# A change to a kernel

A Trainium2 kernel in raw Bass. Each change is traced through the code before it is run; then its result is given, and at the end why.

## The inputs

From the reference program:

~~~python
D_MODEL = 2048
BATCH = 1
SEQ = 256
DEPTH = 1
HEAD_DIM = 128
MIX_WIDTH = D_MODEL
N_HEADS = MIX_WIDTH // HEAD_DIM
N_HEADS_MOBA = N_HEADS // 2
N_HEADS_DIL = N_HEADS - N_HEADS_MOBA
W_MOBA = N_HEADS_MOBA * HEAD_DIM
W_DIL = N_HEADS_DIL * HEAD_DIM
QKV_SPLITS = (W_MOBA, 2 * W_MOBA, 3 * W_MOBA, 3 * W_MOBA + W_DIL, 3 * W_MOBA + 2 * W_DIL)
ROT_DIM = HEAD_DIM // 4
ROPE_THETA = 500000.0
MOBA_BLOCK = 256
MOBA_TOPK = 3
MOBA_QCHUNK = 32
DIL_PAIRS = ((128, 1), (512, 4), (2048, 16))
DIL_BLOCK = 128
D_FF = 4 * D_MODEL
CONV_WIDTH = 3
RMS_EPS = 1e-6
SCALE = HEAD_DIM ** -0.5
NEG = -1e30
kernel_name = 'hymba_moba_dilated_convffn_block'
_drawn_inputs = setup_inputs
def setup_inputs(seed: int = 0) -> dict:
    key = jax.random.key(seed)
    ks = jax.random.split(key, 14)
    f32 = jnp.float32
    def nrm(k, shape, scale):
        return jax.random.normal(k, shape, f32) * scale
    def gain(k, n):
        return 1.0 + 0.02 * jax.random.normal(k, (DEPTH, n), f32)
    return {
        'x': jax.random.normal(ks[0], (BATCH, SEQ, D_MODEL), f32),
        'positions': jnp.broadcast_to(jnp.arange(SEQ, dtype=jnp.int32), (BATCH, SEQ)),
        'attn_pre_g': gain(ks[1], D_MODEL),
        'w_qkv': nrm(ks[2], (DEPTH, D_MODEL, 3 * MIX_WIDTH), D_MODEL ** -0.5),
        'moba_out_g': gain(ks[3], W_MOBA),
        'dil_out_g': gain(ks[4], W_DIL),
        'w_o': nrm(ks[5], (DEPTH, MIX_WIDTH, D_MODEL), MIX_WIDTH ** -0.5),
        'attn_post_g': gain(ks[6], D_MODEL),
        'ffn_pre_g': gain(ks[7], D_MODEL),
        'w_gate': nrm(ks[8], (DEPTH, D_MODEL, D_FF), D_MODEL ** -0.5),
        'w_up': nrm(ks[9], (DEPTH, D_MODEL, D_FF), D_MODEL ** -0.5),
        'conv_w': nrm(ks[10], (DEPTH, CONV_WIDTH, D_FF), CONV_WIDTH ** -0.5),
        'conv_b': nrm(ks[11], (DEPTH, D_FF), 0.01),
        'w_down': nrm(ks[12], (DEPTH, D_FF, D_MODEL), D_FF ** -0.5),
        'ffn_post_g': gain(ks[13], D_MODEL),
    }
def setup_inputs(seed=0):
    import zlib
    import numpy as np
    out = dict(_drawn_inputs(seed))
    spreads = {}
    factors = {'moba_out_g': 17.632,
     'dil_out_g': 16.813,
     'attn_post_g': 3.406,
     'ffn_pre_g': 3.417,
     'conv_b': 24.02,
     'ffn_post_g': 16.659}
    for name, (base, spread) in spreads.items():
        noise = np.random.default_rng([zlib.crc32(name.encode()), seed]).standard_normal(out[name].shape)
        drawn = base * np.exp(spread * noise) if base else spread * noise
        out[name] = __import__('jax').numpy.asarray(drawn.astype(out[name].dtype))
    for name, factor in factors.items():
        out[name] = (out[name] * factor).astype(out[name].dtype)
    return out
~~~

## The kernel

This version passes the check below. Parts that the changes do not touch are left out, as marked.

~~~python
from contextlib import ExitStack
import concourse.bass as bass
from concourse import mybir
ALU = mybir.AluOpType
ACT = mybir.ActivationFunctionType
AX_X = mybir.AxisListType.X
F32 = mybir.dt.float32
F32R = mybir.dt.float32r
I32 = mybir.dt.int32
P = 128
SEQ = 256
D = 2048
DFF = 4 * D
DH = 128
HEADS = D // DH
# ... lines 16 to 18 left out
KT = D // P
FT = DFF // P
CHUNK = 512
CT = CHUNK // P
QUADS = HEADS // CT
CHUNKS_PER_GROUP = GROUP_W // CHUNK
UNIT = 1024
RING = 4
CHUNK_UNITS = KT // 2
QUAD_UNITS = 3 * CHUNK_UNITS
OUT_CHUNKS = D // CHUNK
O_START = QUADS * QUAD_UNITS
O_UNITS = OUT_CHUNKS * CHUNK_UNITS
F_START = O_START + O_UNITS
F_ITERS = DFF // CHUNK
# ... lines 34 to 48 left out
class Chain:
    def __init__(self, eng, sem):
        self.eng, self.sem, self.base, self.n = eng, sem, 0, 0
    def link(self, ins):
        ins.then_inc(self.sem, 1)
# ... lines 54 to 58 left out
    def enter(self, i, first, per_step):
        self.entry = self.base + self.n
        self.base = (i - first) * per_step + self.entry
        self.per_step, self.n = per_step, 0
# ... lines 63 to 69 stand in the diff
        def sb(name, shape, dt=F32):
            return ctx.enter_context(nc.sbuf_tensor(name, shape, dt))
        def sem(name):
            return ctx.enter_context(nc.semaphore(name))
# ... lines 74 to 79 left out
        hT_hi, hT_lo = hT[:, :, 0, :], hT[:, :, 1, :]
# ... lines 81 to 83 left out
        ident = sb("ident", [P, P])
        ones = sb("ones", [P, P])
        diag = sb("diag", [P, TT, P])
        post_g = sb("post_g", [P, D])
        ffn_g = sb("ffn_g", [P, D])
        cols = sb("cols", [P, 3 * KT])
# ... lines 90 to 107 left out
        KIB = 1024
# ... lines 109 to 113 left out
        def place(name, shape, dt=F32, at=None):
            if at is not None:
                plan["at"] = at
            size = 4
            for n in shape[1:]:
                size *= n
            t = nc.alloc_sbuf_tensor_at(name, shape, dt, offset=arena_at + plan["at"])
            plan["at"] += size
            assert plan["at"] <= ARENA, (name, plan["at"])
            return t
# ... lines 124 to 133 left out
        o_sq = place("o_sq", [P, SEQ])
        sq_sum = [place(f"sq_sum{g}", [P, SEQ]) for g in range(2)]
        shuffled = [place(f"shuffled{s}", [ROT, SEQ]) for s in range(2)]
        mask_t = place("mask_t", [P, 2, KEYS])
        count_t = place("count_t", [P, 2, KEYS])
        row_max = sb("row_max", [P, TT])
# ... lines 140 to 145 stand in the diff
        conv_acc = [place(f"conv_acc{s}", [P, SEQ]) for s in range(2)]
        act_g = place("act_g", [P, CT, SEQ])
        a_hi = [place(f"a_hi{s}", [P, 2, SEQ], F32R) for s in range(2)]
        a_lo = [place(f"a_lo{s}", [P, 2, SEQ], F32R) for s in range(2)]
        trash = place("trash", [P, TT, D], at=0)
        y_out = place("y_out", [P, TT, D], at=0)
        square_out = place("square_out", [P, TT * OUT_CHUNKS, CHUNK])
        angle = place("angle", [ROT, SEQ], at=48 * KIB)
# ... lines 154 to 160 stand in the diff
        Q_BANK, K_BANK, V_BANK, S_BANK, O_BANK = 0, 2, 4, 6, 7
# ... lines 162 to 173 stand in the diff
        s_used = sem("unit_used")
        s_xT = sem("resid_transposed")
        s_hT_hi = sem("hT_hi_ready")
        s_hT_lo = sem("hT_lo_ready")
# ... lines 178 to 193 left out
        s_rope = sem("rope_done")
        s_score = sem("scores_ready")
        s_max = sem("row_max_ready")
# ... lines 197 to 225 left out
        s_dve = sem("dve_steps")
        s_pool = sem("pool_steps")
        HALF = CHUNK_UNITS // 2
        o_units = ([(c, kp) for c in range(OUT_CHUNKS) for kp in range(HALF)]
# ... lines 230 to 237 stand in the diff
            return i * QUAD_UNITS + CHUNK_UNITS
        def k_done(i):
            return i * QUAD_UNITS + 2 * CHUNK_UNITS
        def v_done(i):
            return i * QUAD_UNITS + 3 * CHUNK_UNITS
        def y_done(c):
            return O_START + o_last[c] + 1
        def gate_done(i):
            return i * F_UNITS + (F_START + CHUNK_UNITS)
# ... lines 247 to 252 stand in the diff
        o_rows = w_o.rearrange("(k p) n -> p k n", p=P)
        gate_rows = w_gate.rearrange("(k p) n -> p k n", p=P)
# ... lines 255 to 258 left out
        def _(sp):
            def load(rnd, s, src, parts):
                wait_from(sp, s_lo, 4 * rnd + s - 3)
                dst = stage[s][:, :].rearrange("p (a n) -> p a n", a=parts)
                sp.dma_start(dst, src).then_inc(s_stage[s], 16)
# ... lines 264 to 277 stand in the diff
                sp.dma_start(cols[:, KT:2 * KT], ffn_pre_g).then_inc(s_const, 16)
                sp.dma_start(cols[:, 2 * KT:3 * KT], moba_dil_g).then_inc(s_const, 16)
# ... lines 280 to 301 stand in the diff
                         down_rows[:, bass.ds(i * 4 + 2 * (n // 4) + n % 2, 1),
                                   (n % 4 // 2) * UNIT:(n % 4 // 2 + 1) * UNIT], 1)
            for t in range(TT):
                for c in (0, 2):
                    sp.wait_ge(s_res, t * OUT_CHUNKS + c + 1)
                    sp.dma_start(out_rows[:, t, c * CHUNK:(c + 1) * CHUNK],
                                 y_out[:, t, c * CHUNK:(c + 1) * CHUNK]).then_inc(s_store, 16)
# ... lines 309 to 316 stand in the diff
            nc.scalar.activation(table_warm[:, :], ones[:, 0:1], ACT.Copy)
            def high_part(rnd, s):
                act.wait_ge(s_stage[s], 16 * (rnd + 1))
                wait_from(act, s_used, 4 * rnd + s - 3)
                nc.scalar.copy(w_hi[s][:, :], stage[s][:, :]).then_inc(s_hi, 1)
            def first_high_part():
# ... lines 323 to 330 stand in the diff
                                         ACT.Copy, scale=cols[:, gain + k:gain + k + 1]).then_inc(s_hT_hi, 1)
            def residual_sumsq(t, c):
                cs = slice(c * CHUNK, (c + 1) * CHUNK)
                nc.scalar.activation(trash[:, t, cs], resid[:, t, cs], ACT.Square,
                                     accum_out=x_sumsq[:, t, c:c + 1]).then_inc(s_sumsq, 1)
            def attend(i, n, at):
                for h in range(CT):
                    g = i * CT + (h - CT)
                    if n == at[h] + 4:
                        act.wait_ge(s_max, g + 1)
# ... lines 341 to 343 left out
                    if n == at[h] + 7:
                        act.wait_ge(s_pT, g + 1)
                        nc.scalar.copy(pT[:, :], bank[O_BANK][:, 0:KEYS]).then_inc(s_pT_out, 1)
                    if n == at[h] + 8:
                        act.wait_ge(s_pv, g + 1)
                        nc.scalar.copy(oT[:, bass.ds(g, 1), :],
                                       bank[O_BANK][:, 0:SEQ]).then_inc(s_o_out, 1)
# ... lines 351 to 353 left out
            def v_rows(i):
                act.wait_ge(s_used, v_done(i))
                for t in range(TT):
                    nc.scalar.activation(V[:, t, :], bank[V_BANK + t][:, :], ACT.Copy,
                                         scale=rms_row[:, t:t + 1]).then_inc(s_v_out, 1)
            def mix_high(half):
# ... lines 360 to 371 stand in the diff
                            high_part(0, 1)
                            high_part(0, 2)
                        if 1 <= n < KT // 2:
# ... lines 375 to 384 stand in the diff
                        continue
                    high_part(i * (QUAD_UNITS // RING) + n // RING, n % RING)
# ... lines 387 to 389 left out
                    if isinstance(i, int) and n in (10, 14):
# ... lines 391 to 424 left out
            def gate_cross_out(i, n):
# ... lines 426 to 431 left out
                nc.scalar.copy(gate_cross[j % 2][:, :],
                               bank[GATE_BANKS[j]][:, SEQ:2 * SEQ]).then_inc(s_gate_cross, 1)
            def up_cross_out(i, n):
# ... lines 435 to 440 left out
                nc.scalar.copy(up_cross[j % 2][:, :],
                               bank[UP_BANKS[j]][:, SEQ:2 * SEQ]).then_inc(s_up_cross, 1)
            def ffn_gelu(i, n):
# ... lines 444 to 447 left out
                act.wait_ge(s_conv, i * CT + j + 1)
                nc.scalar.activation(act_g[:, j, :], conv_acc[j % 2][:, :],
# ... lines 450 to 456 stand in the diff
                    high_parts_ahead(n + 2, n + 3)
                if n > KT // 2 + 1:
# ... lines 459 to 474 left out
            def down(i):
                for n in range(D_UNITS):
                    if n % 4 == 0:
                        kk = n // 4
# ... lines 479 to 482 left out
                        nc.scalar.copy(a_hi[kk][:, :, :],
                                       aT[:, bass.ds(i * 4 + 2 * kk, 2), :]).then_inc(s_a_hi, 1)
# ... lines 485 to 506 left out
        def _(pool):
            chain = Chain(pool, s_pool)
            nc.gpsimd.memset(ones[:, :], 1.0).then_inc(s_ones, 1)
# ... lines 510 to 557 left out
            def scale_gelu(i, j):
                pool.wait_ge(s_gelu, i * CT + j + 1)
                nc.gpsimd.tensor_tensor(act_g[:, j, :], act_g[:, j, :], rms_bc[:, :],
                                        ALU.mult).then_inc(s_gelu_rms, 1)
# ... lines 562 to 568 left out
        def _(dve):
            chain = Chain(dve, s_dve)
            def low_part(rnd, s):
                dve.wait_ge(s_hi, 4 * rnd + s + 1)
                wait_from(dve, s_used, 4 * rnd + s - 3)
                nc.vector.tensor_tensor(w_lo[s][:, :], stage[s][:, :], w_hi[s][:, :].bitcast(F32),
                                        ALU.subtract).then_inc(s_lo, 1)
            def first_low_part():
                dve.wait_ge(s_hi_first, 1)
                nc.vector.tensor_tensor(w_lo[0][:, 0:CHUNK], stage[0][:, 0:CHUNK],
                                        w_hi[0][:, 0:CHUNK].bitcast(F32), ALU.subtract).then_inc(s_lo_first, 1)
# ... lines 580 to 589 stand in the diff
                        op0=ALU.mult, op1=ALU.subtract).then_inc(s_hT_lo, 1)
            def add_up(parts, t0=0, t1=TT):
                chain.link(nc.vector.tensor_reduce(sumsq[:, t0:t1], parts[:, t0:t1, :], AX_X, ALU.add))
                chain.settle()
            def mean_square_of(t):
                nc.vector.tensor_scalar(var[:, t:t + 1], sumsq[:, t:t + 1], 1.0 / D, EPS,
                                        ALU.mult, ALU.add).then_inc(s_var, 1)
            def mean_square(width):
                nc.vector.tensor_scalar(var[:, :], sumsq[:, :], 1.0 / width, EPS,
                                        ALU.mult, ALU.add).then_inc(s_var, 1)
            def diagonals(k, factor=rms_row):
                dve.wait_ge(s_rms, k + 1)
                for t in range(TT):
                    nc.vector.tensor_scalar(diag[:, t, :], ident[:, :], factor[:, t:t + 1], None,
                                            ALU.mult).then_inc(s_diag, 1)
# ... lines 605 to 611 stand in the diff
                chain.settle()
                chain.link(nc.vector.tensor_scalar(angle[:, :], turns[:, :], rope_c[:, 0:1], None, ALU.mult))
                chain.settle()
                chain.link(nc.vector.tensor_scalar(turns[:, :], angle[:, :], 0.15915494309189535, ROUND_MAGIC,
                                                   ALU.mult, ALU.add))
# ... lines 617 to 624 left out
            def sine_inputs():
# ... lines 626 to 630 left out
                nc.vector.tensor_scalar(cos_arg[:, :], cos_arg[:, :], -1.0, 1.5707963267948966,
                                        ALU.mult, ALU.add).then_inc(s_angle, 1)
            def sign_sines():
                dve.wait_ge(s_sin, 2)
                nc.vector.tensor_scalar(rope_sin[:, :], rope_sin[:, :], rope_c[:, 1:2], None,
                                        ALU.mult).then_inc(s_table, 1)
            def attend(i, n, at, group):
                for h in range(CT):
                    g = i * CT + (h - CT)
                    if n == at[h] + 4:
# ... lines 641 to 648 left out
                        nc.vector.tensor_scalar(neg_max[:, :], row_max[:, :], -SCALE, None,
                                                ALU.mult).then_inc(s_max, 1)
                    if n == at[h] + 5:
# ... lines 652 to 662 left out
                        for t, (a, b) in enumerate(((0, P), (P, KEYS))):
                            nc.vector.tensor_scalar(probs[:, a:b], probs[:, a:b], rden[:, t:t + 1], None,
                                                    ALU.mult).then_inc(s_prob, 1)
            def take_head(i, part, h):
                t, b, done, left = ((qT, Q_BANK, q_done, s_q_out), (kT, K_BANK, k_done, s_k_out))[part]
                dve.wait_ge(s_used, done(i))
                wait_from(dve, s_score, i * CT + (h - CT + 1)
                          if not (isinstance(i, int) and i == 0) else 0)
                nc.vector.tensor_tensor(t[:, h, :], bank[b + h // 2][:, (h % 2) * SEQ:(h % 2 + 1) * SEQ],
                                        rms_bc[:, :], ALU.mult).then_inc(left, 1)
                dve.wait_ge(left, i * CT + h + 1)
                idx = i * (2 * CT) + part * CT + h
                wait_from(dve, s_rope, idx - 1 if not (isinstance(i, int) and i == 0 and part == 0 and h < 2)
                          else 0)
# ... lines 677 to 683 stand in the diff
                                        ALU.mult, ALU.add).then_inc(s_var, 1)
            def mix_heads(half):
                for k in range(half * CT, (half + 1) * CT):
                    nc.vector.scalar_tensor_tensor(out=oT[:, k, :], in0=oT[:, k, :],
                                                   scalar=cols[:, 2 * KT + k:2 * KT + k + 1],
                                                   in1=group_bc[:, :], op0=ALU.mult,
                                                   op1=ALU.mult).then_inc(s_mix, 1)
            def mix_low(half):
                dve.wait_ge(s_mix_hi, half + 1)
                sl = slice(half * CT, (half + 1) * CT)
                nc.vector.tensor_tensor(mixT_lo[:, sl, :], oT[:, sl, :], mixT_hi[:, sl, :].bitcast(F32),
                                        ALU.subtract).then_inc(s_mix_lo, 1)
            def quad(i):
                first = isinstance(i, int) and i == 0
# ... lines 698 to 704 stand in the diff
                    if first and n == 0:
                        first_low_part()
                    if first and n == 1:
                        low_part(0, 1)
                        low_part(0, 2)
                    if first and 1 <= n < KT // 2:
                        low_part((n + 2) // RING, (n + 2) % RING)
                    if not first or n > KT // 2 + 1:
                        low_part(i * (QUAD_UNITS // RING) + n // RING, n % RING)
                    if first and n == 4:
                        angles()
                    if first and n == 6:
# ... lines 717 to 731 stand in the diff
                        group_stats(0)
                        diagonals(1, group_row)
                    if last and n in (7, 10):
                        mix_heads((n - 7) // 3)
                    if last and n in (10, 14):
                        mix_low((n - 10) // 4)
# ... lines 738 to 744 stand in the diff
            quad(0)
            dve.wait_ge(s_const, 16 * 5)
            with dve.Fori(1, QUADS - 1) as i:
                chain.enter(i, 1, 6 * CT)
                quad(i)
            chain.leave(QUADS - 2)
            quad(QUADS - 1)
            def take_y(c, t, k):
# ... lines 753 to 767 stand in the diff
                if m in (GROUP_AT + 6, GROUP_AT + 7):
                    mix_low(m - GROUP_AT - 4)
# ... lines 770 to 773 left out
            def add_y(c, t, a=0, b=CHUNK):
                cs = slice(c * CHUNK + a, c * CHUNK + b)
                nc.vector.scalar_tensor_tensor(out=resid[:, t, cs], in0=y_gain[:, t, cs],
                                               scalar=rms_row[:, t:t + 1], in1=resid[:, t, cs],
                                               op0=ALU.mult, op1=ALU.add).then_inc(s_resid, 1)
# ... lines 779 to 798 left out
            def take_gate(i, n):
# ... lines 800 to 822 left out
                nc.vector.scalar_tensor_tensor(out=acc[:, 2:SEQ], in0=gate[:, 0:SEQ - 2], scalar=col(0),
                                               in1=acc[:, 2:SEQ], op0=ALU.mult, op1=ALU.add).then_inc(s_conv, 1)
            def take_up(i, n):
# ... lines 826 to 837 left out
                nc.vector.tensor_tensor(aT[:, bass.ds(f, 1), :], up_sum[:, :],
                                        act_g[:, j, :], ALU.mult).then_inc(s_up_out, 1)
            for n in range(F_UNITS):
                if n < KT // 2:
                    if n == 7:
# ... lines 843 to 850 stand in the diff
                        add_y(1, 1)
                    if n == 1:
# ... lines 853 to 875 left out
            def down(i):
                for n in range(D_UNITS):
                    if n % 4 == 0:
                        kk = n // 4
                        dve.wait_ge(s_a_hi, i * 2 + kk + 1)
                        nc.vector.tensor_tensor(a_lo[kk][:, :, :], aT[:, bass.ds(i * 4 + 2 * kk, 2), :],
                                                a_hi[kk][:, :, :].bitcast(F32), ALU.subtract).then_inc(s_a_lo, 1)
# ... lines 883 to 889 left out
            def take_down(b):
                t, cs = b // OUT_CHUNKS, slice(b % OUT_CHUNKS * CHUNK, (b % OUT_CHUNKS + 1) * CHUNK)
                nc.vector.tensor_tensor(y_out[:, t, cs], bank[b][:, :], ffn_g[:, cs],
                                        ALU.mult).then_inc(s_d_out, 1)
            def finish_rows(t):
# ... lines 895 to 904 left out
                for c in range(OUT_CHUNKS):
                    cs = slice(c * CHUNK, (c + 1) * CHUNK)
# ... lines 907 to 925 stand in the diff
            def broadcast(k, b):
                pe.wait_ge(s_diag, (k + 1) * TT)
                for t in range(TT):
                    ins = nc.tensor.matmul(bank[b][:, t * P:(t + 1) * P], ones[:, :], diag[:, t, :],
                                           start=True, stop=True)
                ins.then_inc(s_bc, 1)
            def column_unit(rnd, s, kp, first_bank, opening=False):
                if not opening:
                    pe.wait_ge(s_lo, 4 * rnd + s + 1)
                for kk in range(2):
                    k = 2 * kp + kk
                    if opening:
                        pe.wait_ge(s_hT_lo, kk + 1)
                        pe.wait_ge((s_lo_first, s_lo)[kk], 1)
                    for j in range(CT):
                        o = bank[first_bank + j // 2][:, (j % 2) * SEQ:(j % 2 + 1) * SEQ]
                        w = slice(kk * CHUNK + j * P, kk * CHUNK + (j + 1) * P)
                        nc.tensor.matmul(o, w_hi[s][:, w], hT_lo[:, k, :], start=(k == 0 and j % 2 == 0),
                                         stop=False, skip_group_check=True)
                        nc.tensor.matmul(o, w_hi[s][:, w], hT_hi[:, k, :], start=False,
                                         stop=False, skip_group_check=True)
# ... lines 947 to 956 stand in the diff
                            nc.tensor.matmul(bank[banks[j]][:, :], w_hi[s][:, w], hT[:, k, :, :],
                                             start=(k == 0), stop=False, skip_group_check=True)
                        for j in range(j0, j0 + 2):
                            w = slice(kk * CHUNK + j * P, kk * CHUNK + (j + 1) * P)
                            ins = nc.tensor.matmul(bank[banks[j]][:, SEQ:2 * SEQ], w_lo[s][:, w],
                                                   hT_hi[:, k, :], start=False, stop=(k == KT - 1),
                                                   skip_group_check=True)
                ins.then_inc(s_used, 1)
            def row_unit(rnd, s, kp, banks, hi, lo, last, tiles=range(TT)):
                pe.wait_ge(s_lo, 4 * rnd + s + 1)
                for kk in range(2):
                    k = 2 * kp + kk
                    w = slice(kk * CHUNK, (kk + 1) * CHUNK)
                    for t in tiles:
# ... lines 971 to 976 left out
                        ins = nc.tensor.matmul(o, hi[:, k, ts], w_hi[s][:, w], start=False, stop=last and kk == 1,
                                               skip_group_check=True)
                if TT - 1 in tiles:
                    ins.then_inc(s_used, 1)
                return ins
            def group_squares(g):
                pe.wait_ge(s_sq_sum, (g + 1) * GROUP_HEADS + 2)
                for t in range(TT):
                    ins = nc.tensor.matmul(bank[O_BANK][:, SSQ_COL + t:SSQ_COL + t + 1],
                                           sq_sum[g][:, t * P:(t + 1) * P], ones[:, 0:1],
                                           start=True, stop=True)
                ins.then_inc(s_ssq, 1)
            def attend(i, n, at):
                for h in range(CT):
# ... lines 991 to 1000 left out
                    if n == at[h] + 5:
                        pe.wait_ge(s_o_out, 2 * g + 2)
                for h in range(CT):
                    g = i * CT + (h - CT)
                    if n == at[h]:
                        pe.wait_ge(s_rope, i * (2 * CT) + (h - CT + 1))
                        o = bank[S_BANK]
                        nc.tensor.matmul(o[:, 0:P], qT[:, h, 0:P], kT[:, h, 0:P], start=True, stop=True)
                        nc.tensor.matmul(o[:, P:KEYS], qT[:, h, P:SEQ], kT[:, h, :], start=True,
                                         stop=True).then_inc(s_score, 1)
                    if n == at[h] + 3:
                        pe.wait_ge(s_prob, 2 * g + 2)
                        for j in range(3):
                            ins = nc.tensor.transpose(bank[O_BANK][:, j * P:(j + 1) * P],
# ... lines 1015 to 1023 stand in the diff
                for n in range(QUAD_UNITS):
                    rnd, s, kp = i * (QUAD_UNITS // RING) + n // RING, n % RING, n % CHUNK_UNITS
                    if first and 0 < n < KT // 2:
                        pe.wait_ge(s_hT_lo, 2 * n + 2)
                    if not first and n == 0:
# ... lines 1029 to 1031 left out
                    if n == 2 * CHUNK_UNITS:
                        if first:
                            pe.wait_ge(s_hT_lo, KT)
                        else:
                            pe.wait_ge(s_v_out, i * TT)
                    if n < 2 * CHUNK_UNITS:
                        column_unit(rnd, s, kp, (Q_BANK, K_BANK)[n // CHUNK_UNITS],
# ... lines 1039 to 1049 stand in the diff
                    if last and n == 2:
                        broadcast(1, O_BANK)
                    if last and n == 3:
                        pe.wait_ge(s_bc_copied, 2)
                    if not first:
# ... lines 1055 to 1064 stand in the diff
            pe.wait_ge(s_mix_lo, 2)
            pe.wait_ge(s_q_out, QUADS * CT)
            for m, (c, kp) in enumerate(o_units[:-HALF]):
                if m == 4:
                    pe.wait_ge(s_k_out, QUADS * CT)
                if m == 8:
                    pe.wait_ge(s_v_out, QUADS * TT)
# ... lines 1072 to 1083 left out
            for t in range(TT):
                for m in range(O_UNITS - HALF, O_UNITS):
                    c, kp = o_units[m]
                    ins = row_unit((O_START + m) // RING, m % RING, kp, 2 * c, mixT_hi, mixT_lo,
                                   m == o_last[c], (t,))
                if t == 0:
                    ins.then_inc(s_y_first, 1)
# ... lines 1091 to 1106 stand in the diff
                    if first and n == CHUNK_UNITS:
                        pe.wait_ge(s_hT_lo, 2 * KT)
                        pe.wait_ge(s_bc_copied, 4)
# ... lines 1110 to 1116 stand in the diff
                        transpose_updated(n + 2)
                    if first and n == 6:
                        broadcast(3, S_BANK)
            ffn(0)
            with pe.Fori(1, F_ITERS) as i:
                ffn(i)
            def down_rows_of(n, t, first, cols=range(2)):
                kk, half, s, k = n // 4, n % 4 // 2, n % RING, n % 2
                ts = slice(t * P, (t + 1) * P)
                for a, w in ((a_lo, w_hi), (a_hi, w_lo), (a_hi, w_hi)):
                    for c in cols:
                        ins = nc.tensor.matmul(
# ... lines 1129 to 1132 left out
            def down(i):
                first = isinstance(i, int) and i == 0
                for n in range(D_UNITS):
                    kk = n // 4
                    if n % 4 == 0:
                        pe.wait_ge(s_a_lo, i * 2 + kk + 1)
# ... lines 1139 to 1143 left out
                    for t in range(TT):
                        ins = down_rows_of(n, t, first)
                    ins.then_inc(s_used, 1)
# ... lines 1147 to 1150 left out
            for n in range(RING):
                pe.wait_ge(s_a_lo, i * 2 + 1)
                pe.wait_ge(s_lo, i * D_UNITS + (D_START + n + 1))
                for t in range(TT):
                    ins = down_rows_of(n, t, False)
                ins.then_inc(s_used, 1)
            for t in range(TT):
                for half in range(2):
                    for c in range(2):
                        for n in (RING + 2 * half, RING + 2 * half + 1):
# ... lines 1161 to 1163 left out
                            ins = down_rows_of(n, t, False, (c,))
                        ins.then_inc(s_down, 1)
# ... lines 1166 to 1180 left out
    return np.eye(P, dtype=np.float32), mask, count.astype(np.float32), rope
def kernel(x, positions, attn_pre_g, w_qkv, moba_out_g, dil_out_g, w_o, attn_post_g,
           ffn_pre_g, w_gate, w_up, conv_w, conv_b, w_down, ffn_post_g):
    import numpy as np
    import concourse.bacc as bacc
    from concourse.bass_utils import run_bass_kernel_spmd
    identity, mask, count, rope = _shape_constants()
# ... lines 1188 to 1193 stand in the diff
        "moba_dil_g": np.concatenate([_columns(moba_out_g), _columns(dil_out_g)], axis=1),
        "w_o": np.asarray(w_o)[0],
        "attn_post_g": np.asarray(attn_post_g),
        "ffn_pre_g": _columns(ffn_pre_g),
        "w_gate": np.asarray(w_gate)[0],
# ... lines 1199 to 1214 left out
~~~

## The check

Each version is built for the chip and then run in the instruction-level simulator with its race detector on. The run must end, and the outputs must be finite and agree with the reference within bounds. A version can fail by a data race, a semaphore race, a deadlock, NaN or inf, wrong values, a read of memory that it has not written, or a refusal by the build. The simulator fills memory that was never written with NaN and refuses most reads of bytes that still belong to an earlier tile. The race detector takes semaphore waits and drains, with what follows from them, as order. Queue order serves between TensorE's matmuls and transposes, except in the row-tile case below; on another engine it does not order a compute instruction's write after an earlier compute instruction's read, whatever the distance. It also counts as data races, when nothing orders them, two engines on one PSUM bank and 32-partition quadrant, reads included; two matmuls from different row tiles of one tiling mode into one bank and quadrant; and two Pool instructions in which different Q7 cores both read or both write the same 16 partitions, the cores being counted from each operand's start partition. A wait on an engine's compute instruction covers its earlier compute instructions. Most reads of SBUF or PSUM bytes last written under another tensor's name are refused, padding included.

## Change 1, to the kernel above

~~~diff
--- before.py
+++ after.py
@@ -63,7 +63,7 @@
     def leave(self, steps):
         assert self.n == self.per_step, (self.n, self.per_step)
         self.base, self.n = self.entry + steps * self.per_step, 0
-def layer_kernel(nc, x, positions, attn_pre_g, w_qkv, moba_dil_g, w_o, attn_post_g, ffn_pre_g,
+def layer_kernel(nc, x, x_cols, positions, attn_pre_g, w_qkv, moba_dil_g, w_o, attn_post_g, ffn_pre_g,
                  w_gate, w_up, conv, w_down, ffn_post_g, identity, score_mask, key_count,
                  rope_cols, out):
     with ExitStack() as ctx:
@@ -140,6 +140,7 @@
         neg_max = sb("neg_max", [P, TT])
         den = sb("den", [P, TT])
         rden = sb("rden", [P, TT])
+        xT = place("xT", [P, KT, SEQ], at=16 * KIB)
         y_gain = place("y_gain", [P, TT, D], at=48 * KIB)
         aT = place("aT", [P, FT, SEQ], at=0)
         gates = [place(f"gate{s}", [P, SEQ]) for s in range(2)]
@@ -154,7 +155,8 @@
         turns = place("turns", [ROT, SEQ])
         cos_arg = place("cos_arg", [ROT, SEQ])
         pos_i = place("pos_i", [ROT, SEQ], I32)
-        X_PARTS, WARM_UP = 4, 10
+        X_PARTS, WARM_UP = 4, 15
+        XT_AT = (0, 2, 4, 8, 12, KT)
         table_warm = sb("table_warm", [P, 1])
         psum = ctx.enter_context(nc.psum_tensor("psum", [P, 8 * CHUNK], F32))
         bank = [psum[:, b * CHUNK:(b + 1) * CHUNK] for b in range(8)]
@@ -162,12 +164,15 @@
         GATE_BANKS, UP_BANKS = (0, 1, 4, 5), (2, 3, 6, 7)
         SSQ_COL = KEYS
         s_x = [sem(f"x_loaded{q}") for q in range(X_PARTS)]
+        s_x_cols = [sem(f"x_columns_loaded{q}") for q in range(len(XT_AT) - 1)]
         s_hi_first = sem("first_w_hi_half_ready")
         s_lo_first = sem("first_w_lo_half_ready")
-        s_boot = sem("boot_consts_loaded")
+        s_boot = sem("first_gains_loaded")
+        s_ident = sem("identity_loaded")
         s_const = sem("consts_loaded")
         s_rope_in = sem("rope_inputs_loaded")
-        s_gain = sem("gain_rows_loaded")
+        s_post_g = sem("post_gain_rows_loaded")
+        s_ffn_g = sem("ffn_gain_rows_loaded")
         s_stage = [sem(f"stage_full{s}") for s in range(RING)]
         s_hi = sem("w_hi_ready")
         s_lo = sem("w_lo_ready")
@@ -230,8 +235,8 @@
                    + [(c, kp) for c in range(OUT_CHUNKS) for kp in range(HALF, CHUNK_UNITS)])
         o_last = {c: max(m for m, (cc, _) in enumerate(o_units) if cc == c) for c in range(OUT_CHUNKS)}
         ATTEND_AT = (0, 4, 8, 12)
-        ATTEND_TAIL = (-4, -1, 2, 4)
-        GROUP_AT = 10
+        ATTEND_TAIL = (-4, -2, 1, 3)
+        GROUP_AT = 9
         LAST_CHUNK_AT = (OUT_CHUNKS - 1) * HALF
         GROUP_B_AT = OUT_CHUNKS * HALF
         def q_done(i):
@@ -247,6 +252,7 @@
         def up_done(i):
             return i * F_UNITS + (F_START + F_UNITS)
         DOWN_DONE = D_START + D_ITERS * D_UNITS
+        x_col_rows = x_cols.rearrange("(k p) t -> p k t", p=P)
         x_rows = x.rearrange("(t p) d -> p t d", p=P)
         out_rows = out.rearrange("(t p) d -> p t d", p=P)
         qkv_rows = w_qkv.rearrange("(k p) n -> p k n", p=P)
@@ -264,14 +270,20 @@
             def load_x(q):
                 cs = slice(q * (D // X_PARTS), (q + 1) * (D // X_PARTS))
                 sp.dma_start(resid[:, :, cs], x_rows[:, :, cs]).then_inc(s_x[q], 16)
+            def load_x_cols(q):
+                ks = slice(XT_AT[q], XT_AT[q + 1])
+                sp.dma_start(xT[:, ks, :], x_col_rows[:, ks, :]).then_inc(s_x_cols[q], 16)
             def load_quad(i):
                 for part in range(3):
                     col = (i // CHUNKS_PER_GROUP) * (3 * GROUP_W) + part * GROUP_W \
                         + (i % CHUNKS_PER_GROUP) * CHUNK
                     for kp in range(CHUNK_UNITS):
                         n = part * CHUNK_UNITS + kp
-                        if isinstance(i, int) and i == 0 and n < X_PARTS:
-                            load_x(n)
+                        if isinstance(i, int) and i == 0:
+                            if n < len(XT_AT) - 1:
+                                load_x_cols(n)
+                            if 6 <= n < 6 + X_PARTS:
+                                load_x(n - 6)
                         load(i * (QUAD_UNITS // RING) + n // RING, n % RING,
                              qkv_rows[:, 2 * kp:2 * kp + 2, bass.ds(col, CHUNK)], 2)
             def load_constants():
@@ -280,22 +292,25 @@
                 sp.dma_start(conv_c[:, :, :], conv).then_inc(s_const, 16)
                 sp.dma_start(mask_t[:, :, :], score_mask.rearrange("g p k -> p g k")).then_inc(s_const, 16)
                 sp.dma_start(count_t[:, :, :], key_count.rearrange("g p k -> p g k")).then_inc(s_const, 16)
-                sp.dma_start(post_g[:, :], attn_post_g.to_broadcast((P, D))).then_inc(s_gain, 16)
-                sp.dma_start(ffn_g[:, :], ffn_post_g.to_broadcast((P, D))).then_inc(s_gain, 16)
             load_quad(0)
             load_constants()
             with sp.Fori(1, QUADS - 1) as i:
                 load_quad(i)
+            sp.dma_start(post_g[:, :], attn_post_g.to_broadcast((P, D))).then_inc(s_post_g, 16)
             load_quad(QUADS - 1)
             for m, (c, kp) in enumerate(o_units):
                 load((O_START + m) // RING, m % RING,
                      o_rows[:, 2 * kp:2 * kp + 2, c * CHUNK:(c + 1) * CHUNK], 2)
-            with sp.Fori(0, F_ITERS) as i:
+            def load_ffn(i):
                 for n in range(F_UNITS):
                     rows = gate_rows if n < CHUNK_UNITS else up_rows
                     kp = n % CHUNK_UNITS
                     load(i * (F_UNITS // RING) + F_START // RING + n // RING, n % RING,
                          rows[:, 2 * kp:2 * kp + 2, bass.ds(i * CHUNK, CHUNK)], 2)
+            load_ffn(0)
+            sp.dma_start(ffn_g[:, :], ffn_post_g.to_broadcast((P, D))).then_inc(s_ffn_g, 16)
+            with sp.Fori(1, F_ITERS) as i:
+                load_ffn(i)
             with sp.Fori(0, D_ITERS) as i:
                 for n in range(D_UNITS):
                     load(i * (D_UNITS // RING) + D_START // RING + n // RING, n % RING,
@@ -309,8 +324,8 @@
             sp.wait_ge(s_store, 16 * OUT_CHUNKS * TT)
         @block.scalar
         def _(act):
-            act.dma_start(ident[:, :], identity).then_inc(s_boot, 16)
             act.dma_start(cols[:, 0:KT], attn_pre_g).then_inc(s_boot, 16)
+            act.dma_start(ident[:, :], identity).then_inc(s_ident, 16)
             act.dma_start(pos_i[:, :], positions.to_broadcast((ROT, SEQ))).then_inc(s_rope_in, 16)
             act.dma_start(rope_c[:, :], rope_cols).then_inc(s_rope_in, 16)
             act.wait_ge(s_ones, 1)
@@ -323,8 +338,15 @@
                 act.wait_ge(s_stage[0], 16)
                 nc.scalar.copy(w_hi[0][:, 0:CHUNK], stage[0][:, 0:CHUNK]).then_inc(s_hi_first, 1)
                 nc.scalar.copy(w_hi[0][:, CHUNK:UNIT], stage[0][:, CHUNK:UNIT]).then_inc(s_hi, 1)
-            def residual_high(b, done, gain):
-                act.wait_ge(s_xT, done + b + 1)
+            def x_part(k):
+                return max(q for q in range(len(XT_AT) - 1) if XT_AT[q] <= k)
+            def input_high(b):
+                act.wait_ge(s_x_cols[x_part(2 * b)], 16)
+                for k in (2 * b, 2 * b + 1):
+                    nc.scalar.activation(hT_hi[:, k, :], xT[:, k, :], ACT.Copy,
+                                         scale=cols[:, k:k + 1]).then_inc(s_hT_hi, 1)
+            def residual_high(b, gain):
+                act.wait_ge(s_xT, b + 1)
                 for kk in range(2):
                     k = 2 * b + kk
                     nc.scalar.activation(hT_hi[:, k, :], bank[UP_BANKS[b % 4]][:, kk * SEQ:(kk + 1) * SEQ],
@@ -360,12 +382,12 @@
                 act.wait_ge(s_mix, (half + 1) * CT)
                 nc.scalar.copy(mixT_hi[:, half * CT:(half + 1) * CT, :],
                                oT[:, half * CT:(half + 1) * CT, :]).then_inc(s_mix_hi, 1)
-            act.wait_ge(s_boot, 16 * 2)
+            act.wait_ge(s_boot, 16)
             def quad(i):
                 for n in range(QUAD_UNITS):
                     if isinstance(i, int) and i == 0:
                         if n < KT // 2:
-                            residual_high(n, 0, 0)
+                            input_high(n)
                         if n == 0:
                             first_high_part()
                         if n == 1:
@@ -375,10 +397,11 @@
                             high_part((n + 2) // RING, (n + 2) % RING)
                         if n > KT // 2 + 1:
                             high_part(n // RING, n % RING)
-                        if 1 <= n <= KT // 2:
-                            act.wait_ge(s_x[(n - 1) // 2], 16)
-                            residual_sumsq((n - 1) % 2, (n - 1) // 2)
-                        if n == 9:
+                        if 7 <= n < 7 + X_PARTS:
+                            act.wait_ge(s_x[n - 7], 16)
+                            residual_sumsq(0, n - 7)
+                            residual_sumsq(1, n - 7)
+                        if n == 12:
                             act.wait_ge(s_angle, 1)
                             nc.scalar.activation(rope_sin[:, :], angle[:, :], ACT.Sin).then_inc(s_sin, 1)
                             nc.scalar.activation(rope_cos[:, :], cos_arg[:, :], ACT.Sin).then_inc(s_sin, 1)
@@ -450,7 +473,7 @@
                                      ACT.Gelu_apprx_tanh).then_inc(s_gelu, 1)
             for n in range(F_UNITS):
                 if n < KT // 2:
-                    residual_high(n, KT // 2, KT)
+                    residual_high(n, KT)
                 if n == 1:
                     high_parts_ahead(RING - 1, RING)
                 if 2 <= n < KT // 2:
@@ -580,10 +603,16 @@
                 dve.wait_ge(s_hi, 1)
                 nc.vector.tensor_tensor(w_lo[0][:, CHUNK:UNIT], stage[0][:, CHUNK:UNIT],
                                         w_hi[0][:, CHUNK:UNIT].bitcast(F32), ALU.subtract).then_inc(s_lo, 1)
+            def input_low(b):
+                for k in (2 * b, 2 * b + 1):
+                    dve.wait_ge(s_hT_hi, k + 1)
+                    nc.vector.scalar_tensor_tensor(
+                        out=hT_lo[:, k, :], in0=xT[:, k, :], scalar=cols[:, k:k + 1],
+                        in1=hT_hi[:, k, :].bitcast(F32), op0=ALU.mult, op1=ALU.subtract).then_inc(s_hT_lo, 1)
             def residual_low(b, done, gain):
-                dve.wait_ge(s_hT_hi, done + 2 * b + 2)
                 for kk in range(2):
                     k = 2 * b + kk
+                    dve.wait_ge(s_hT_hi, done + k + 1)
                     nc.vector.scalar_tensor_tensor(
                         out=hT_lo[:, k, :], in0=bank[UP_BANKS[b % 4]][:, kk * SEQ:(kk + 1) * SEQ],
                         scalar=cols[:, gain + k:gain + k + 1], in1=hT_hi[:, k, :].bitcast(F32),
@@ -605,7 +634,8 @@
             def keep_broadcast(k, dst, b):
                 dve.wait_ge(s_bc, k + 1)
                 nc.vector.tensor_copy(dst[:, :], bank[b][:, 0:SEQ]).then_inc(s_bc_copied, 1)
-            dve.wait_ge(s_boot, 16 * 2)
+            dve.wait_ge(s_boot, 16)
+            dve.wait_ge(s_ident, 16)
             def angles():
                 dve.wait_ge(s_rope_in, 32)
                 chain.link(nc.vector.tensor_copy(turns[:, :], pos_i[:, :]))
@@ -677,7 +707,7 @@
                 nc.vector.tensor_copy(wait_carrier[:, :], t[0:ROT, h, 0:1])
                 nc.vector.stream_shuffle(shuffled[h % 2][:, :], t[0:ROT, h, :],
                                          [(c + ROT // 2) % ROT for c in range(ROT)]).then_inc(s_shuf, 1)
-            Q_AT, K_AT = (12, 13, 14, 18), (19, 20, 21, 22)
+            Q_AT, Q_AT_FIRST, K_AT = (12, 13, 14, 18), (15, 16, 17, 18), (19, 20, 21, 22)
             def group_stats(g):
                 dve.wait_ge(s_ssq, g + 1)
                 nc.vector.tensor_scalar(var[:, :], bank[O_BANK][:, SSQ_COL:SSQ_COL + TT], 1.0 / GROUP_W, EPS,
@@ -698,7 +728,7 @@
                 last = isinstance(i, int) and i == QUADS - 1
                 for n in range(QUAD_UNITS):
                     if first and n < KT // 2:
-                        residual_low(n, 0, 0)
+                        input_low(n)
                     if last and n == 6:
                         keep_broadcast(1, group_bc, O_BANK)
                         dve.wait_ge(s_bc_copied, 2)
@@ -717,15 +747,15 @@
                         reduced_angles()
                     if first and n == 8:
                         sine_inputs()
+                    if first and n == 14:
+                        sign_sines()
                     if first and n == 11:
-                        sign_sines()
-                    if first and n == 9:
                         dve.wait_ge(s_sumsq, TT * OUT_CHUNKS)
                         add_up(x_sumsq)
                         mean_square(D)
-                    if first and n == 10:
+                    if first and n == 12:
                         diagonals(0)
-                    if first and n == 12:
+                    if first and n == 14:
                         keep_broadcast(0, rms_bc, S_BANK)
                         dve.wait_ge(s_bc_copied, 1)
                     if last and n == 4:
@@ -738,7 +768,7 @@
                     if not first:
                         attend(i, n, ATTEND_AT, 1 if last else 0)
                     for h in range(CT):
-                        if n == Q_AT[h]:
+                        if n == (Q_AT_FIRST if first else Q_AT)[h]:
                             take_head(i, 0, h)
                         if n == K_AT[h]:
                             take_head(i, 1, h)
@@ -753,15 +783,16 @@
                 dve.wait_ge(s_y_sq, k + 1)
                 nc.vector.tensor_tensor(y_gain[:, t, c * CHUNK:(c + 1) * CHUNK], bank[2 * c + t][:, :],
                                         post_g[:, c * CHUNK:(c + 1) * CHUNK], ALU.mult).then_inc(s_y_out, 1)
-            dve.wait_ge(s_gain, 32)
+            dve.wait_ge(s_post_g, 16)
             for m in range(O_UNITS):
+                if m == GROUP_AT + 4:
+                    group_stats(1)
                 if m == GROUP_AT + 5:
                     keep_broadcast(2, group_bc, S_BANK)
                     dve.wait_ge(s_bc_copied, 3)
                 low_part((O_START + m) // RING, m % RING)
                 attend(QUADS, m, ATTEND_TAIL, 1)
                 if m == GROUP_AT + 4:
-                    group_stats(1)
                     diagonals(2, group_row)
                 if m in (GROUP_AT + 5, GROUP_AT + 6):
                     mix_heads(m - GROUP_AT - 3)
@@ -843,8 +874,8 @@
                         dve.wait_ge(s_sumsq, 2 * TT * OUT_CHUNKS)
                         add_up(x_sumsq)
                         mean_square(D)
+                        diagonals(5)
                         low_part((F_START + n + 2) // RING, (n + 2) % RING)
-                        diagonals(5)
                     residual_low(n, KT, KT)
                     if n == 0:
                         low_part(F_START // RING, 1)
@@ -907,19 +938,23 @@
                     nc.vector.scalar_tensor_tensor(out=y_out[:, t, cs], in0=y_out[:, t, cs],
                                                    scalar=rms_row[:, t:t + 1], in1=resid[:, t, cs],
                                                    op0=ALU.mult, op1=ALU.add).then_inc(s_res, 1)
+            dve.wait_ge(s_ffn_g, 16)
             for t in range(TT):
                 finish_rows(t)
         @block.tensor
         def _(pe):
+            def stay_warm(products):
+                for _ in range(products):
+                    nc.tensor.matmul(bank[V_BANK + 1][:, 0:P], ones[:, :], ones[:, :], start=True, stop=True)
             def transpose_rows(b, t):
                 for kk in range(2):
                     k = 2 * b + kk
                     ins = nc.tensor.transpose(bank[UP_BANKS[b % 4]][:, kk * SEQ + t * P:kk * SEQ + (t + 1) * P],
                                               resid[:, t, k * P:(k + 1) * P], ident[:, :])
                 return ins
-            def transpose_residual(b, b_done):
+            def transpose_residual(b):
                 if b >= 4:
-                    pe.wait_ge(s_hT_lo, b_done + 2 * (b - 4) + 2)
+                    pe.wait_ge(s_hT_lo, KT + 2 * (b - 4) + 2)
                 for t in range(TT):
                     ins = transpose_rows(b, t)
                 ins.then_inc(s_xT, 1)
@@ -947,10 +982,12 @@
                         ins = nc.tensor.matmul(o, w_lo[s][:, w], hT_hi[:, k, :], start=False,
                                                stop=(k == KT - 1), skip_group_check=True)
                 ins.then_inc(s_used, 1)
-            def split_unit(rnd, s, kp, banks):
+            def split_unit(rnd, s, kp, banks, opening=False):
                 pe.wait_ge(s_lo, 4 * rnd + s + 1)
                 for kk in range(2):
                     k = 2 * kp + kk
+                    if opening:
+                        pe.wait_ge(s_hT_lo, KT + k + 1)
                     for j0 in range(0, CT, 2):
                         for j in range(j0, j0 + 2):
                             w = slice(kk * CHUNK + j * P, kk * CHUNK + (j + 1) * P)
@@ -1015,9 +1052,7 @@
                                                       probs[:, j * P:(j + 1) * P], ident[:, :])
                         ins.then_inc(s_pT, 1)
             pe.wait_ge(s_ones, 1)
-            for _n in range(WARM_UP):
-                nc.tensor.matmul(bank[V_BANK + 1][:, 0:P], ones[:, :], ones[:, :], start=True, stop=True)
-            pe.wait_ge(s_boot, 16 * 2)
+            stay_warm(WARM_UP)
             def quad(i):
                 first = isinstance(i, int) and i == 0
                 last = isinstance(i, int) and i == QUADS - 1
@@ -1039,11 +1074,7 @@
                                     first and n == 0)
                     else:
                         row_unit(rnd, s, kp, V_BANK, hT_hi, hT_lo, kp == CHUNK_UNITS - 1)
-                    if first and n < 6:
-                        if n % 2 == 0:
-                            pe.wait_ge(s_x[n // 2 + 1], 16)
-                        transpose_residual(n + 2, 0)
-                    if first and n == 9:
+                    if first and n == 11:
                         broadcast(0, S_BANK)
                     if last and n == 0:
                         group_squares(0)
@@ -1055,10 +1086,8 @@
                         attend(i, n, ATTEND_AT)
                     if last:
                         attend(QUADS, n - QUAD_UNITS, ATTEND_TAIL)
-            pe.wait_ge(s_x[0], 16)
-            for b in range(2):
-                transpose_residual(b, 0)
             quad(0)
+            pe.wait_ge(s_ident, 16)
             with pe.Fori(1, QUADS - 1) as i:
                 quad(i)
             quad(QUADS - 1)
@@ -1091,16 +1120,18 @@
             pe.wait_ge(s_resid, 1)
             for b in range(2):
                 transpose_rows(b, 0)
+            stay_warm(7)
             for b in range(2):
                 pe.wait_ge(s_resid, OUT_CHUNKS + 1 + b)
                 transpose_rows(b, 1).then_inc(s_xT, 1)
+            stay_warm(4)
             def transpose_updated(b):
                 pe.wait_ge(s_resid, OUT_CHUNKS + b // 2 + 2)
-                transpose_residual(b, KT)
+                transpose_residual(b)
             def ffn(i):
                 first = isinstance(i, int) and i == 0
                 for n in range(F_UNITS):
-                    if first and n < KT // 2:
+                    if first and 0 < n < KT // 2:
                         pe.wait_ge(s_hT_lo, KT + 2 * n + 2)
                     if not first and n == 0:
                         pe.wait_ge(s_gate_out, i * CT)
@@ -1110,7 +1141,8 @@
                     if not first and n == CHUNK_UNITS:
                         pe.wait_ge(s_up_sum, i * CT)
                     split_unit(i * (F_UNITS // RING) + F_START // RING + n // RING, n % RING,
-                               n % CHUNK_UNITS, (GATE_BANKS, UP_BANKS)[n // CHUNK_UNITS])
+                               n % CHUNK_UNITS, (GATE_BANKS, UP_BANKS)[n // CHUNK_UNITS],
+                               first and n == 0)
                     if first and n < 6:
                         if n == 0:
                             pe.wait_ge(s_y_out, OUT_CHUNKS * TT)
@@ -1188,6 +1220,7 @@
     conv = np.concatenate([np.asarray(conv_w)[0], np.asarray(conv_b)], axis=0)
     arrays = {
         "x": np.asarray(x).reshape(SEQ, D),
+        "x_cols": np.asarray(x).reshape(SEQ, D).T,
         "positions": np.asarray(positions).reshape(1, SEQ),
         "attn_pre_g": _columns(attn_pre_g),
         "w_qkv": np.asarray(w_qkv)[0],
~~~

### Trace

1. Hunks in order.
 - New argument `x_cols`; `xT` [P, 16, 256] at 16 KiB of the arena.
 - `WARM_UP` 15; `XT_AT` splits xT into parts k 0-1, 2-3, 4-7, 8-11, 12-15.
 - New semaphores `s_x_cols`, `s_ident`, `s_post_g`, `s_ffn_g`.
 - `ATTEND_TAIL` (-4, -2, 1, 3); `GROUP_AT` 9.
 - SP: five column loads at n=0..4, row loads at n=6..9, gain rows later, FFN iteration 0 peeled.
 - ACT: `input_high` from xT; `residual_high(b, gain)`; sums of squares at n=7..10; sines at 12.
 - DVE: `input_low`; `residual_low` waits per k; statistics at 11, diagonals at 12, broadcast copy at 14, first Q heads at 15..18; `group_stats(1)` earlier; `diagonals(5)` before a `low_part`; `s_ffn_g` wait.
 - PE: opening transposes removed, `stay_warm` on bank 5, `split_unit` opening waits, broadcast 0 at n=11.
 - Host: `x_cols` array.

2. `xT` bytes: 16·256·4 = 16384, so arena 16..32 KiB. `trash` is 2·2048·4 = 16 KiB from 0, and `angle` starts at 48 KiB; neither meets xT. The writer is the SP DMA under the name xT. ACT reads after `act.wait_ge(s_x_cols[x_part(2 * b)], 16)`; b=0 takes part 0, b=3 (k=6) part 2, b=7 (k=14) part 4. DVE reads after `s_hT_hi` ≥ k+1, which follows that wait. Constants such as `mask_t` may share those bytes, but they load after unit 23 of quad 0, whose load waits `s_lo` ≥ 20. That count follows `input_low(7)` on DVE, and through it the ACT reads. The reuse is ordered.

3. Can the opening deadlock? SP issues column part 4 at n=4 before the wait of load 4 (`s_lo` ≥ 1). ACT n=2 runs `input_high(2)`, then the high part of unit 4, needing `s_used` ≥ 1; PE unit 0 needs hT_lo 1 and 2, made by DVE n=0. Middle: ACT n=7 needs unit 9 staged (`s_lo` ≥ 6) and `s_used` ≥ 6, both fed by units 0..5. Row part 3 is issued before load 9, after load 8 waits `s_lo` ≥ 5. ACT n=10 therefore finishes eight sums, and DVE n=11 passes `s_sumsq` ≥ 8. No cycle there.

4. PE n=11 broadcasts after unit 11 and waits `s_diag` ≥ 2. DVE produces it at n=12 after `low_part` 12, needing `s_hi` ≥ 13 and `s_used` ≥ 9; PE already stands at 12 used. DVE n=14 copies after `s_bc` ≥ 1 and settles with `s_bc_copied` ≥ 1 before heads at 15. Sines: angle inputs at DVE 8, ACT 12, sign at DVE 14, ahead of the first `s_rope` wait at n=17. These counts agree. The producer of `s_rms` is left out.

5. Removed waits. PE no longer waits `s_boot` or `s_x`; it reads `ident` only after `pe.wait_ge(s_ident, 16)`, placed after quad 0. DVE waits `s_ident` before the diagonals. Later users of `resid` follow `s_sumsq` ≥ 8, which follows all four `s_x` waits. `s_xT` now counts only FFN transposes, matching `s_xT` ≥ b+1. Trash writes precede DVE's n=11 wait, so heads written at 15 onwards come after them.

6. Input arithmetic: `scale=cols[:, k:k + 1]` on x^T, then the low part x·g minus the high part. Row k·128+p of `x_cols` lands in partition p, slice k. Values hold. `cols[:, 0:KT]` is covered by `s_boot` ≥ 16 on both engines.

7. The changed `residual_low`. It serves the FFN, with `done` = KT. Its wait was `done + 2 * b + 2`, both halves of the bank; now it is `dve.wait_ge(s_hT_hi, done + k + 1)` inside the kk loop. In b=0, ACT executes two activations from `bank[UP_BANKS[b % 4]][:, kk * SEQ:(kk + 1) * SEQ]`: bank 2, columns 0..255 (count 17), then columns 256..511 (count 18). DVE kk=0 waits for 17 and reads bank 2, columns 0..255. Does anything order ACT's second read against DVE's first? DVE's wait for 18 comes only before its own kk=1.

8. Could an earlier DVE wait close it? In n=0 the printed branch runs `residual_low(n, KT, KT)` before `low_part(F_START // RING, 1)`, and the n==7 branch is not taken. No wait inside `residual_low` before its kk=0 read covers ACT's second activation, the increment to 18; that activation does not wait for DVE's kk=0 read either, since `s_xT` ≥ 1 is its only wait in `residual_high`. The pair is one bank, all four quadrants, two engines, both reads. The Trainium skill's PSUM page states that ScalarE-read with VectorE-read on one bank and quadrant raises a collision even at disjoint columns. The race remains.

9. In quad 0 the same per-k wait in `input_low` is harmless, because xT is SBUF. In the FFN the pattern repeats for b=1..7 with banks 3, 6, 7, 2 and so on, unless an unrelated `s_hi` wait covers some trip.

10. Remaining places. `stay_warm(7)` writes bank 5, which held output chunk 2, tile 1, after only `s_resid` ≥ 1; the order of `take_y` is left out, so nothing is concluded. `split_unit` opening waits KT+1 and KT+2 replace the unit wait correctly. `s_ffn_g` is awaited before `finish_rows`; the calls of `take_down` are left out. `post_g` loads before the last quad and is awaited before its use.

11. Tail: heads at -4, -2, 1, 3. PE n=1 waits head 0's output, produced by ACT step 4, whose high part needs `s_used` three behind; PE has passed unit 1, so it is reachable. Head 1 at PE n=3 against ACT step 6 is alike. `group_stats(1)` at m=13 needs PE's second group sum, whose place is left out; this is undecided.

12. Weighing: the opening, counts and arena reuse hold on the printed lines. The unordered ACT and DVE reads of bank 2 at the first FFN unit exist on every schedule as far as waits go, and the detector counts reads of one bank. The forecast is a data race at `residual_low` kk=0 against `residual_high` kk=1.

Verdict before the run: it fails with a data race (chance of passing: 5 in 100).

### Result

The version failed with a data race.

~~~text
PsumBankConflict: PSUM bank conflict (core 0): PE WRITE(psum) and the earlier DVE READ(psum) both use PSUM bank 6, partitions 0-31, and nothing orders them: the earlier instruction is DVE instruction #373 and engine PE is only synchronized with DVE instructions through #367.
Prior Instruction I-2931 : DVE TensorTensor wait:S[scores_ready]>=13 out=[dt.float32@masked_55_set:[[384, 128], [1, 384]]] in=[dt.float32@psum_set+3072:[[4096, 128], [1, 384]], dt.float32@mask_t_64_set+384:[[768, 128], [1, 384]]] op=AluOpType.add  update:S[dve_steps]++1
Current Instruction I-5730 :  PE Matmult wait:S[rope_done]>=30 out=[dt.float32@psum_set+3072:[[4096, 128], [1, 128]]] in=[dt.float32@kT_53_set+256:[[1024, 128], [1, 128]], dt.float32@qT_52_set+256:[[1024, 128], [1, 128]]] start_tensor_calc=True stop_tensor_calc=True tile_size=(128, 128) tile_position=(0, 0) 
~~~

## Trying a fix

The message's PE write, behind `rope_done` at least 30, is the score product of head 13 into bank 6. The DVE read, behind `scores_ready` at least 13, is the mask addition of head 12. The new `ATTEND_TAIL` scores them at steps -4 and -2, but PE waits for head 12's `s_prob` only at step -1; at the old -1 that wait came first. Head 3 of the tail was covered by head 1's `s_o_out` wait at `at[1] + 5`, behind ACT's `s_max` wait. A repair needs head 13 back at -1 and, for the pairs two steps apart, a PE wait on the previous head's `s_max`. Trace steps 7 and 8 name another slip, in `residual_low`, mended here. Whether `stay_warm(7)` overwrites bank 5 before its row 1 reader is not settled by the printed lines; bank 0 is provably read by `s_resid` 1.

~~~diff
--- before.py
+++ after.py
@@ -236,5 +236,5 @@
         o_last = {c: max(m for m, (cc, _) in enumerate(o_units) if cc == c) for c in range(OUT_CHUNKS)}
         ATTEND_AT = (0, 4, 8, 12)
-        ATTEND_TAIL = (-4, -2, 1, 3)
+        ATTEND_TAIL = (-4, -1, 1, 3)
         GROUP_AT = 9
         LAST_CHUNK_AT = (OUT_CHUNKS - 1) * HALF
@@ -613,5 +613,5 @@
                 for kk in range(2):
                     k = 2 * b + kk
-                    dve.wait_ge(s_hT_hi, done + k + 1)
+                    dve.wait_ge(s_hT_hi, done + 2 * b + 2)
                     nc.vector.scalar_tensor_tensor(
                         out=hT_lo[:, k, :], in0=bank[UP_BANKS[b % 4]][:, kk * SEQ:(kk + 1) * SEQ],
@@ -946,5 +946,5 @@
             def stay_warm(products):
                 for _ in range(products):
-                    nc.tensor.matmul(bank[V_BANK + 1][:, 0:P], ones[:, :], ones[:, :], start=True, stop=True)
+                    nc.tensor.matmul(bank[Q_BANK][:, 0:P], ones[:, :], ones[:, :], start=True, stop=True)
             def transpose_rows(b, t):
                 for kk in range(2):
@@ -1041,4 +1041,6 @@
                     g = i * CT + (h - CT)
                     if n == at[h]:
+                        if isinstance(i, int):
+                            pe.wait_ge(s_max, g)
                         pe.wait_ge(s_rope, i * (2 * CT) + (h - CT + 1))
                         o = bank[S_BANK]
~~~

Each tail score now follows the previous head's row maximum, so its mask read is over. At PE step 1 the wait needs DVE step 3, and at step 3 DVE step 5; both need fewer used units than PE has finished, so no cycle is expected. `residual_low` again waits for both ACT reads of its bank. The main risk is in the left-out group sums, output chunk waits and probability reuse, where the moved `GROUP_AT` may hide another race. Chance of passing: 66 in 100.

The patched version passed the check.

The run confirms the three order changes together; no hunk was tested alone, and nothing ran on a chip. "A repair needs head 13 back at -1" is false: `pe.wait_ge(s_max, g)` orders the pair at -2 as well. Nor does every pair two steps apart need that wait. With heads 13 and 14 at -1 and 1, PE's step 1 already waits head 12's `s_o_out` ≥ 26, which ACT raises at its step 4 or later, behind its `s_max` ≥ 14 wait of step 3; this reading too rests partly on left-out lines. With heads 14 and 15 at 1 and 3, no printed wait does the same, so whether the new wait is needed there is left open. The patch cures the race but gives up that earlier step. The `stay_warm` hunk guesses at left-out lines; "provably" and head 15's `s_o_out` cover rest on some too.

## Why change 1 failed

The PSUM skill page gives the rule: a TensorE write and a VectorE read in one bank and quadrant at the same time collide, so something must order them. With `ATTEND_TAIL = (-4, -1, 2, 4)`, PE first met head 12's `at[h] + 3` wait, `s_prob` ≥ 26, and only then wrote the next head's scores. With head 13 at -2, the write comes one step before that wait. `s_rope` counts rotated heads and says nothing of the mask add; `s_max` does, since DVE raises it after that add. A chip run of the failing version is exposed too, with a bank collision or head 12's scores overwritten before being read (not run).

The trace in hindsight. The class came out right by a wrong cause: the trace chose the ACT and DVE reads of bank 2 at the first FFN unit, whereas the run stopped earlier, in the attention tail. Step 12's forecast pair is therefore not the reported one. Step 11 listed the spacing -4, -2 but tested only for deadlock, not reuse of `S_BANK`.

The fault of steps 7 and 8 is a second one by the printed waits, with no run reporting it. The patched version lacks it: `done + 2 * b + 2` waits for both ACT reads.

Step 10's doubt on `stay_warm(7)` is not settled, because the patched version writes bank 0 instead of bank 5. Step 11's doubt on `group_stats(1)` is cleared for the checker, in the patched version, by the pass.

To carry over. When the spacing of pipelined heads that share one PSUM bank is shortened, list for each pair which wait stands between the old head's last reader and the new head's first matmul, since a wait tied to another offset may now come after it.
